# A change to a kernel

A Trainium2 kernel in Tile. Each change is traced through the code before it is run; then its result is given, and at the end why.

## The inputs

From the reference program:

~~~python
D_MODEL = 1024
BATCH = 1
SEQ = 256
DEPTH = 2
DEC_BATCH = 8
DEC_SEQ = 4
PAST_LEN = 2048
PAGE_SIZE = 128
CHUNK = 64
BR_W = D_MODEL // 2
N_BRANCH = 3
M_HEADS = 4
M_HD = BR_W // M_HEADS
M_W = M_HEADS * M_HD
G_HEADS = 4
G_DK = BR_W // (2 * G_HEADS)
G_DV = BR_W // G_HEADS
G_KW = G_HEADS * G_DK
G_VW = G_HEADS * G_DV
G_RANK = 16
G_TAU = 16.0
S_HD = 64
S_HEADS = BR_W // S_HD
S_W = S_HEADS * S_HD
S_GROUPS = 2
S_HG = S_HEADS // S_GROUPS
S_STATE = 64
S_CONV = 4
S_XBC = S_W + 2 * S_GROUPS * S_STATE
P_HEADS = 8
P_NKEYS = 128
P_EXPERTS = P_NKEYS * P_NKEYS
P_QDIM = 256
P_HALF = P_QDIM // 2
P_TOPK = 16
P_BLOCK = 128
DN_ALPHA = (2.0 * DEPTH) ** 0.25
DN_BETA = (8.0 * DEPTH) ** -0.25
EPS = 1e-5
IN_SIZES = (M_W, M_W, M_W, M_W, M_HEADS, M_HEADS,
            G_KW, G_KW, G_VW, G_VW, G_RANK,
            S_W, S_XBC, S_HEADS,
            N_BRANCH * D_MODEL)
IN_W = sum(IN_SIZES)
kernel_name = 'hybrid_mlstm_gla_ssd_peer_step'
~~~

The reference program's inputs, by name, type and shape:

~~~text
x_prompt: float32 [1, 256, 1024]
x_sample: float32 [8, 4, 1024]
state_mlstm_C: float32 [2, 8, 4, 128, 128]
state_mlstm_n: float32 [2, 8, 4, 128]
state_mlstm_m: float32 [2, 8, 4]
state_gla_S: float32 [2, 8, 4, 64, 128]
state_ssm_h: float32 [2, 8, 8, 64, 64]
state_conv: float32 [2, 8, 3, 768]
w_in: float32 [2, 1024, 7968]
m_i_bias: float32 [2, 4]
m_f_bias: float32 [2, 4]
m_norm: float32 [2, 512]
g_a_up: float32 [2, 16, 256]
g_a_bias: float32 [2, 256]
g_norm: float32 [2, 512]
s_conv_w: float32 [2, 4, 768]
s_conv_b: float32 [2, 768]
s_dt_bias: float32 [2, 8]
s_A_log: float32 [2, 8]
s_D: float32 [2, 8]
s_norm: float32 [2, 512]
w_branch: float32 [2, 3, 512, 1024]
w_out: float32 [2, 1024, 1024]
ln1_g: float32 [2, 1024]
ln1_b: float32 [2, 1024]
p_wq: float32 [2, 1024, 2048]
p_keys: float32 [2, 8, 2, 128, 128]
p_u: float32 [2, 16384, 1024]
p_v: float32 [2, 16384, 1024]
ln2_g: float32 [2, 1024]
ln2_b: float32 [2, 1024]
~~~

## The kernel

This version passes the check below. Parts that the changes do not touch are left out, as marked.

~~~python
import math
from contextlib import ExitStack
import concourse.bass as bass
import concourse.tile as tile
from concourse import mybir
F32 = mybir.dt.float32
F32R = mybir.dt.float32r
BF16 = mybir.dt.bfloat16
F16 = mybir.dt.float16
I32 = mybir.dt.int32
I16 = mybir.dt.int16
U8 = mybir.dt.uint8
U32 = mybir.dt.uint32
AF = mybir.ActivationFunctionType
OP = mybir.AluOpType
AX = mybir.AxisListType
PSUM = bass.MemoryType.PSUM
DEPTH = 2
T = 288
TP = 256
SEGS = ((0, 128), (128, 128), (256, 32))
NEG = -1.0e30
ALPHA = (2.0 * DEPTH) ** 0.25
EPS = 1e-5
J1 = 100
NGATE = 12
NW2 = 12
NROW = 8
NS2 = 4
NST = 6
NRAW, NHI = 3, 4
SIGP = 3
STEPS = 80
SIGM = 4
SIGS = 6
START = 12
TINY = 3
NO = 2
NG = 8
NB = 16
NGB = 4
XPRE = (3, 7)
PEX = 6
RU = (0.25, 0.5, 1.05)
GS = 2.0 ** 15
RATE = (24, 30, 18, 6, 24, 14, 12)
PC = {}
# ... lines 48 to 50 left out
    PC[_name] = _n
    _n += _w
NPC = _n
C_SMALL, C_XBC, C_MQ, C_MK, C_MV, C_GQK, C_GV, C_SZ, C_MO, C_GR, C_GATE = 0, 1, 7, 11, 15, 19, 23, 27, 31, 35, 39
BRANCHES = (2, 0, 1)
def bc(ap, shape):
    return ap.to_broadcast(shape)
class Kernel:
    def __init__(self, tc, I, O, stop=None, dbg=None):
        self.tc, self.nc, self.I, self.O, self.stop, self.dbg = tc, tc.nc, I, O, stop, dbg
        nc = self.nc
        self.pe, self.ve, self.ac, self.gp, self.sy = nc.tensor, nc.vector, nc.scalar, nc.gpsimd, nc.sync
    def dump(self, name, ap):
        if self.dbg is not None and name in self.dbg:
            self.sy.dma_start(self.dbg[name], ap)
    def ps_pj(self, name):
        return self.psum.tile([128, 512], F32, tag="pj", name=name, bufs=2)
    def ps_rc(self, name):
        return self.psum.tile([128, 512], F32, tag="rc", name=name, bufs=6)
    def build(self):
        tc = self.tc
        with ExitStack() as ctx:
            self.manual = ctx.enter_context(ExitStack())
            self.cpool = ctx.enter_context(tc.tile_pool(name="const", bufs=1))
            self.stream = ctx.enter_context(tc.tile_pool(name="stream", bufs=2))
            self.keep = ctx.enter_context(tc.tile_pool(name="keep", bufs=1))
            self.psum = ctx.enter_context(tc.tile_pool(name="psum", bufs=1, space=PSUM))
            with tc.tile_pool(name="ctmp", bufs=1) as self.ctmp:
                self.constants()
            self.xT = self.keep.tile([128, 8, T], F32, name="xT")
            self.operands()
            for L in range(DEPTH):
                self.L = L
                self.layer()
                if self.stop is not None and self.stop[1] == L:
                    return
            for k in range(8):
                self.sy.dma_start(self.O["y"][:, k], self.xT[:, k])
    def operands(self):
        self.xh = self.keep.tile([128, 8, T], F32R, tag="xh", name="xh")
        self.xl = self.keep.tile([128, 8, T], F32R, tag="xl", name="xl")
    def constants(self):
        ve, gp = self.ve, self.gp
        def const(shape, dt, name):
            t = self.cpool.tile(shape, dt, name=name)
            setattr(self, name, t)
            return t
        def temp(shape, dt, name):
            return self.ctmp.tile(shape, dt, name=name)
        jp = temp([128, 128], I32, "jp")
        gp.iota(jp, pattern=[[1, 128]], base=0, channel_multiplier=-1)
        ident = const([128, 128], F32, "ident")
        ve.tensor_scalar(ident, jp, 0.0, None, op0=OP.is_equal)
        negm = const([128, 128], F32, "negm")
        ve.tensor_scalar(negm, jp, 0.0, NEG, op0=OP.is_lt, op1=OP.mult)
# ... lines 106 to 119 left out
    def constants2(self):
        ve, gp, ident, negm = self.ve, self.gp, self.ident, self.negm
        def temp(shape, dt, name):
            return self.mx.tile(shape, dt, tag="w5", name=name, bufs=8)
        tj = temp([128, 128], I32, "tj")
        gp.iota(tj, pattern=[[1, 128]], base=0, channel_multiplier=0)
        si = temp([128, 1], I32, "si")
        gp.iota(si, pattern=[[0, 1]], base=0, channel_multiplier=1)
# ... lines 128 to 131 left out
        ve.tensor_scalar(ts, si, 31, None, op0=OP.bitwise_and)
        ve.tensor_scalar(ts, ts, 2, None, op0=OP.logical_shift_right)
# ... lines 134 to 136 left out
        ve.tensor_scalar(ti, tj, 2, None, op0=OP.logical_shift_right)
        ve.tensor_scalar(ta, ti, tf, NEG, op0=OP.not_equal, op1=OP.mult)
# ... lines 139 to 144 left out
        ve.tensor_scalar(aident, ident, ALPHA, None, op0=OP.mult)
        sel32 = self.sel32
        ve.tensor_copy(tf, si)
        ve.tensor_scalar(ta, tj, tf, None, op0=OP.subtract)
        ve.tensor_copy(ti, ta)
        ve.tensor_scalar(ti, ti, 31, None, op0=OP.bitwise_and)
# ... lines 151 to 161 left out
    def constants3(self):
        gp, mx = self.gp, self.mx
        rm = self.rm = mx.tile([128, T], F32, tag="rm", name="rm")
        gp.memset(rm, 1.0)
        rb = self.rb = mx.tile([4, T], F32, tag="rb", name="rb")
# ... lines 167 to 170 left out
        selg = self.selg = mx.tile([8, 4, 128], F32, tag="selg", name="selg")
        for g in range(2):
            gp.tensor_copy(selg[:, :, g * 64:(g + 1) * 64],
                           bc(self.ident[:8, 4 * g:4 * g + 4].unsqueeze(2), [8, 4, 64]))
    def split(self, r, hi, lo, eng=None):
        self.ac.activation(hi, r, AF.Copy)
        (eng or self.ve).tensor_tensor(lo, r, hi.bitcast(F32), op=OP.subtract)
    def load(self, src):
        r = self.stream.tile([128, 8, 128], F32, tag="raw", name="raw", bufs=NRAW)
        self.sy.dma_start(r, src)
        return r
    def hilo(self, r, half, eng=None):
        p = self.stream.tile([128, 8, 128], F32R, tag="hl", name="hl", bufs=NHI)
        hi, lo = p[:, :4], p[:, 4:]
        self.split(r[:, 4 * half:4 * half + 4], hi, lo, eng)
        return hi, lo
    def whole(self, r, eng=None):
        hi, lo = (self.stream.tile([128, 8, 128], F32R, tag="hl", name="hl", bufs=NHI) for _ in range(2))
        self.split(r, hi, lo, eng)
        return hi, lo
    def prefetch(self, srcs, n):
        self.ahead = [(self.load(src), [None, None]) for src in srcs]
        for r, parts in self.ahead[:n]:
            parts[:] = [self.hilo(r, h) for h in range(2)]
    def presplit(self, half):
        r, parts = self.ahead[0]
        parts[half] = self.hilo(r, half, self.gp)
    def weights(self, src, eng=None):
        r, parts = self.ahead.pop(0) if self.ahead else (self.load(src), [None, None])
        if not any(parts):
            hi, lo = self.whole(r, eng)
            return [hi[:, k] for k in range(8)], [lo[:, k] for k in range(8)]
        parts = [parts[i] or self.hilo(r, i) for i in range(2)]
        return [[parts[k // 4][i][:, k % 4] for k in range(8)] for i in range(2)]
    def proj(self, src, name, n=T, eng=None):
        wh, wl = self.weights(src, eng)
        ps = self.ps_pj(name)[:, :n]
        for k in range(8):
            self.pe.matmul(ps, wh[k], self.xh[:, k, :n], start=(k == 0), stop=False)
            self.pe.matmul(ps, wh[k], self.xl[:, k, :n], start=False, stop=False)
        for k in range(8):
            self.pe.matmul(ps, wl[k], self.xh[:, k, :n], start=False, stop=(k == 7))
        return ps
    def pc(self, name, i=0, lo=0, hi=128):
        return self.par[lo:hi, PC[name] + i:PC[name] + i + 1]
    def layer(self):
        tc, L, I = self.tc, self.L, self.I
# ... lines 218 to 224 left out
        self.par = self.pars[L]
        with tc.tile_pool(name="mix", bufs=1) as self.mx:
# ... lines 227 to 233 left out
    def params(self, L):
        if L == 0:
            self.pars = {}
        self.pars[L] = self.keep.tile([128, NPC], F32, tag="par", name="par", bufs=2)
        self.gp.dma_start(self.pars[L], self.I["par"][L])
    def add(self, src, operands, dones):
        self.jobs += [(src, operands[i], dones[i]) for i in range(2)]
    def add_x(self, src, xh, xl, done):
        self.add(src, [[(xh[:, 4 * i + k], xl[:, 4 * i + k]) for k in range(4)] for i in range(2)], (None, done))
    def add_z(self, j, done):
        self.add_x(self.I["win"][self.L, j], self.xh, self.xl, done)
    def feed(self):
# ... lines 246 to 251 left out
        ps = None
        while True:
# ... lines 254 to 264 left out
            if first:
                ps = self.ps_pj("pz")[:, :T]
            for m, (xh, xl) in enumerate(operands):
                last = m == 3 and done is not None
                self.pe.matmul(ps, hi[:, m], xh, start=(first and m == 0), stop=False)
                yield 1
                self.pe.matmul(ps, hi[:, m], xl, start=False, stop=False)
                yield 1
                self.pe.matmul(ps, lo[:, m], xh, start=False, stop=last)
                if last:
                    done(ps)
                    ps = None
# ... lines 277 to 279 left out
            self.fed = k // 2
    def leave(self):
        self.ahead = [(self.raws[i], [self.parts.get(2 * i + h) for h in range(2)])
                      for i in sorted(self.raws) if i >= self.last]
    def pump(self, n):
        for _ in range(n):
            if next(self.feeder) == 0:
                return False
        return True
    def until(self, job):
        while not (job() if callable(job) else self.fed >= job):
            assert self.pump(1)
    def all_gates(self, n):
        return all((n, o) in self.gates for o in range(8))
    def exp_ln(self):
        self.ac.add_instruction(mybir.InstLoadActFuncSet(name=self.nc.get_next_instruction_name(), act_func_set_id=6))
    def z4(self, name, dt=F32, tag=None):
        return self.mx.tile([128, 4, T], dt, tag=tag or name, name=name)
    def w2(self, name, n=128):
        if n == 128:
            return self.mx.tile([128, 512], F32, tag="w2", name=name, bufs=NW2)
        return self.mx.tile([128, 128], F32, tag="w5", name=name, bufs=8)
    def stack(self, name, x, width, left):
        t = self.mx.tile([128, 512], F32R, tag="w2", name=name, bufs=NW2)[:, :width]
        self.ac.activation(t[0:32], x, AF.Copy)
        i, j = (32, 64) if left else (64, 32)
        self.ac.activation(t[j:j + 32], x, AF.Copy)
        self.ve.tensor_tensor(t[i:i + 32], x, t[0:32].bitcast(F32), op=OP.subtract)
        return t
    def masked(self, t, h, bh):
        vm = self.mx.tile([128, 512], F32R, tag="w2", name="vm", bufs=NW2).rearrange("p (b d) -> p b d", d=128)
        for b in range(4):
            self.ac.activation(vm[:96, b], t[:96, h * 128:(h + 1) * 128].bitcast(F32), AF.Copy,
                               scale=self.bm8[:96, 4 * bh + b:4 * bh + b + 1])
        return vm
    def st2(self, name, shape, src):
        t = self.mx.tile(shape, F32, tag="st2", name=name, bufs=NST)
        self.sy.dma_start(t, src)
        return t
    def row(self, name, p):
        return self.mx.tile([p, T], F32, tag="row", name=name, bufs=NROW)
    def mixers(self):
        ve, ac, pe, L, I, mx = self.ve, self.ac, self.pe, self.L, self.I, self.mx
        self.jobs, self.fed = [], 0
        self.feeder = self.feed()
        NXP = 3 + TP + 56
        xp = []
        for half in range(2):
            t = mx.tile([128, 3, NXP], F32, tag=f"mixed{half}", name=f"xp{half}")
# ... lines 329 to 331 left out
        cst = mx.tile([128, 6, 8, 3], F32, tag="cst", name="cst")
        self.gp.dma_start(cst, I["conv"][L])
        self.constants3()
        self.xs = [mx.tile([128, T], F32, tag="xs", name="xs", bufs=5) for _ in range(4)]
        self.bcs = mx.tile([128, 2, T], F32, tag="bc", name="bcs")
# ... lines 337 to 339 left out
        self.ss = mx.tile([128, 4, T], F32, tag="sg4", name="ss", bufs=3)
# ... lines 341 to 344 left out
        for base, dst, scale in ((C_MQ, self.q, 128 ** -0.5), (C_MK, self.k, 1.0), (C_MV, self.v, 1.0)):
            for h in range(4):
                self.add_z(base + h, lambda ps, d=dst[:, h], s=scale: ac.activation(d, ps, AF.Copy, scale=s))
        self.gqk, self.gv = self.z4("gqk"), self.z4("gv")
# ... lines 349 to 354 left out
        self.so = mx.tile([128, 4, T], F32, tag="sg4", name="so", bufs=3)
# ... lines 356 to 387 left out
    def add_gates(self, i, j):
        for i in range(i, j):
            n, o = divmod(i, 8)
            def done(ps, n=n, o=o):
                g = self.gates[n, o] = self.mx.tile([128, T], F32, tag="gate", name="gate", bufs=NGATE)
                self.gate(ps, g)
            done.n = n
            self.add_z(C_GATE + i, done)
    def gate(self, ps, dst, kind=None):
        self.ac.activation(dst, ps, AF.Sigmoid if self.sig else AF.Copy)
        if not self.sig:
            self.raw_gates.append((dst, kind))
    def gate_r(self, ps, i):
        if i == 0:
            self.sr = self.mx.tile([128, 4, T], F32, tag="sg4", name="sr", bufs=3)
        self.ac.activation(self.sr[:, i], ps, AF.Copy)
        self.sr_done = i == 3
    def sigmoids(self, n, kinds=(None, "so")):
        while any(k in kinds for _, k in self.raw_gates):
            i = [k in kinds for _, k in self.raw_gates].index(True)
            g, _ = self.raw_gates.pop(i)
            self.ac.activation(g, g, AF.Sigmoid)
            self.pump(n)
# ... lines 411 to 423 left out
    def mix(self, ps, n, o):
        ve, mo, g = self.ve, self.mixed[o // 4][:, o % 4], self.gates[n, o]
        if n == 0:
            ve.tensor_tensor(mo, ps, g, op=OP.mult)
        else:
            ve.tensor_tensor(g, ps, g, op=OP.mult)
            ve.tensor_tensor(mo, mo, g, op=OP.add)
        if n == 2:
            self.dump(f"mixed{self.L}_{o}", mo)
            for i in [o - 1] * (o > 0) + [7] * (o == 7):
                self.split(self.mixed[i // 4][:, i % 4], self.mh[:, i], self.ml[:, i])
    def rows(self, ps):
        ve, ac = self.ve, self.ac
        z0 = self.row("z0", 128)
        ac.activation(z0, ps, AF.Identity, bias=self.pc("zb"))
        u0 = self.row("u0", 128)
        ac.activation(u0, z0, AF.Abs)
        ac.activation(u0, u0, AF.Exp, scale=-1.0)
        ac.activation(u0, u0, AF.Ln, bias=1.0)
# ... lines 443 to 450 left out
    def convolve(self, ps, c):
        ve, ac = self.ve, self.ac
# ... lines 453 to 455 left out
        NO = TP + 56
# ... lines 457 to 462 left out
        def late():
            ex = self.w2("cvx")[:, :NO]
            ac.activation(ex, cv, AF.Sigmoid)
            x = self.xs[c] if c < 4 else self.bcs[:, c - 4]
            ve.tensor_tensor(x[:, :TP], cv[:, :TP], ex[:, :TP], op=OP.mult)
            s = lambda a: a[:, TP:].rearrange("p (b r) -> p b r", r=7)[:, :, 3:7]
            ve.tensor_tensor(x[:, TP:].rearrange("p (b r) -> p b r", r=4), s(cv), s(ex), op=OP.mult)
        self.late = late
    def ssd(self):
        ve, ac, gp, pe, L, I, O, mx = self.ve, self.ac, self.gp, self.pe, self.L, self.I, self.O, self.mx
        act4, act2, dt = self.xs, self.bcs, self.dt
        if self.dbg:
            for i in range(4):
                self.dump(f"act{L}_{i}", act4[i])
        acol = mx.tile([8, 1], F32, tag="acol", name="acol")
        ac.activation(acol, self.pc("alog", 0, 0, 8), AF.Exp)
        rs = mx.tile([128, T], F32, tag="rs", name="rs", bufs=2)
        ve.memset(rs, 0.0)
        ve.tensor_copy(rs[0:8], dt)
        da = self.row("da", 8)
        ve.tensor_scalar(da, dt, acol, -1.0, op0=OP.mult, op1=OP.mult)
        lam = self.row("lam", 8)
        ve.tensor_tensor_scan(lam, self.rm[:8], da, 0.0, op0=OP.mult, op1=OP.add)
        ve.tensor_scalar(rs[32:40], lam, -1.0, None, op0=OP.mult)
        dl = self.row("dl", 8)
        for c0, c in ((0, 128), (TP, 4)):
            c1 = TP if c0 == 0 else T
            v = lam[:, c0:c1].rearrange("p (n t) -> p n t", t=c)
            ve.tensor_tensor(dl[:, c0:c1].rearrange("p (n t) -> p n t", t=c),
                             bc(v[:, :, c - 1:c], [8, (c1 - c0) // c, c]), v, op=OP.subtract)
        ac.activation(rs[64:72], dl, AF.Exp)
        hP = mx.tile([128, 4, 64], F32, tag="hP", name="hP")
        ys = act4
        self.pump(START)
        yield 1
        for sg, (c0, n) in enumerate(SEGS):
            cols = slice(c0, c0 + n)
            smp = sg == 2
            if sg == 1:
                cso = mx.tile([128, 6, 9, 3], F32, tag="cso", name="cso")
# ... lines 503 to 513 left out
            col = mx.tile([128, 128], F32, tag="col", name="col", bufs=3)
# ... lines 515 to 522 left out
            if smp:
                bt = [mx.tile([32, 4, 128], F32, tag="st2", name="bt", bufs=NST) for _ in range(2)]
# ... lines 525 to 527 left out
            else:
                bt = mx.tile([128, 128], F32, tag="bt", name="bt", bufs=2)
# ... lines 530 to 643 left out
        hi, lo = self.z4("bsh", F32R), []
        for i in range(4):
            lo.append(mx.tile([128, T], F32R, tag="xs", name="bsl", bufs=5))
# ... lines 647 to 651 left out
    def mlstm(self):
        ve, ac, gp, pe, L, I, O, mx = self.ve, self.ac, self.gp, self.pe, self.L, self.I, self.O, self.mx
        q, k, v = self.q, self.k, self.v
        nS = mx.tile([128, 4, 8], F32, tag="nS", name="nS")
        gp.dma_start(nS, I["n"][L])
        mS = mx.tile([4, 8], F32, tag="mS", name="mS")
# ... lines 658 to 662 left out
        ve.tensor_tensor(c, li, b, op=OP.subtract)
        rs = mx.tile([128, T], F32, tag="rs", name="rs", bufs=2)
        ve.memset(rs, 0.0)
        ve.tensor_copy(rs[0:4], c)
        M = lf
        ve.tensor_tensor_scan(M, self.rb, c, 0.0, op0=OP.add, op1=OP.max)
        mp = mx.tile([4, 10], F32, tag="mp", name="mp")
# ... lines 670 to 678 left out
        ve.tensor_tensor(m, b, M, op=OP.add)
        ex = mx.tile([4, 2 * T + 10], F32, tag="ex", name="ex")
# ... lines 681 to 691 left out
        mo = mx.tile([4, 9], F32, tag="mo", name="mo")
# ... lines 693 to 701 left out
        ec = mx.tile([128, 4, 10], F32, tag="ec", name="ec")
        ac.activation(ec, pec, AF.Copy)
        CP = mx.tile([128, 4, 128], F32, tag="CP", name="CP")
        nP = mx.tile([128, 4], F32, tag="nP", name="nP")
        hm = q
        for sg, (c0, n) in enumerate(SEGS):
# ... lines 708 to 712 left out
            if smp:
                CS = {}
                def load(u):
                    h, bh = divmod(u, 2)
                    CS[u] = self.st2("CS", [128, 4, 128], I["C"][L][:, h, 4 * bh:4 * bh + 4])
                def mask(u):
                    h, bh = divmod(u, 2)
                    return self.masked(vst, h, bh)
# ... lines 721 to 724 left out
            col = mx.tile([128, 128], F32, tag="col", name="col", bufs=3)
# ... lines 726 to 743 left out
            if smp:
                vm = mask(0)
                wgm = mx.tile([32, 4, 8], F32, tag="wgm", name="wgm")
# ... lines 747 to 803 left out
            if smp:
                yield 1
                for u in range(8):
# ... lines 807 to 809 left out
                    S = CS[u]
# ... lines 811 to 866 left out
        hi, lo = self.z4("bmh", F32R, "mk"), self.z4("bml", F32R, "mv")
# ... lines 868 to 887 left out
    def gla(self):
        ve, ac, gp, pe, L, I, O, mx = self.ve, self.ac, self.gp, self.pe, self.L, self.I, self.O, self.mx
        gau = mx.tile([16, 256], F32, tag="gau", name="gau")
        gp.dma_start(gau, I["gau"][L])
        s2 = lambda name: mx.tile([128, 2, T], F32, tag="s2", name=name, bufs=NS2)
# ... lines 893 to 906 left out
        TAU = 1.0 / 16.0
        q, k = qk[:, 0:2], qk[:, 2:4]
        att = [self.w2(f"att{s}").rearrange("p (h t) -> p h t", t=128) for s in range(2)]
        att.append(mx.tile([32, 4, 32], F32, tag="att2", name="att2"))
        def scores(lhs, rhs, sg):
            c0, n = SEGS[sg]
            pa = [self.ps_rc(f"pa{h2}")[:, :2 * n].rearrange("p (h t) -> p h t", t=n) for h2 in range(2)]
            for h in range(4):
                r, hp = slice(64 * (h % 2), 64 * (h % 2) + 64), h // 2
                pe.matmul(pa[h % 2][:n, hp], lhs[r, hp, c0:c0 + n], rhs[r, hp, c0:c0 + n], start=True, stop=True)
            return pa
# ... lines 918 to 923 left out
        def decayed(l):
            B = 1 << l
            nt = T if l < 2 else TP
            X = s2("X")
# ... lines 928 to 939 left out
        for l in range(7):
# ... lines 941 to 943 left out
            else:
                QE = s2("QE")
                ac.activation(QE, lam, AF.Exp, scale=TAU)
                ends = mx.tile([128, 2, 10], F32, tag="ends", name="ends")
                ve.tensor_copy(ends[:, :, 0:2], lam[:, :, 127:TP:128])
                ve.tensor_copy(ends[:, :, 2:], lam[:, :, TP + 3::4])
                KE = lam
                for c0, c1, n, e in ((0, TP, 128, ends[:, :, 0:2]), (TP, T, 4, ends[:, :, 2:])):
                    a = lambda x: x[:, :, c0:c1].rearrange("p h (n t) -> p h n t", t=n)
                    ve.tensor_tensor(a(KE), bc(e.unsqueeze(3), [128, 2, (c1 - c0) // n, n]), a(lam), op=OP.subtract)
                ac.activation(KE, KE, AF.Exp, scale=TAU)
                el = mx.tile([128, 2, 8], F32, tag="el", name="el")
                ve.tensor_copy(el, QE[:, :, TP + 3::4])
                elc = mx.tile([128, 2], F32, tag="elc", name="elc")
                ve.tensor_copy(elc, QE[:, :, TP - 1])
                ve.tensor_tensor(QE, QE, q, op=OP.mult)
                QS = mx.tile([128, 2, 2, 32], F32, tag="QS", name="QS")
# ... lines 961 to 963 left out
            yield 1
            for sg, (c0, n) in enumerate(SEGS):
                if c0 < nt:
                    pa = scores(X, X, sg)
                    for h2 in range(2):
                        ve.copy_predicated(att[sg][:n, h2::2], bc(self.masks[:n, None, l, :n], [n, 2, n]), pa[h2][:n])
        yield 1
        SP = mx.tile([128, 2, 128], F32, tag="SP", name="SP")
        hg = v
        for sg, (c0, n) in enumerate(SEGS):
# ... lines 974 to 976 left out
            if smp:
                SS = {}
                def load(u):
                    hp, bh = divmod(u, 2)
                    SS[u] = self.st2("SS", [128, 4, 128], I["S"][L][:, hp, 4 * bh:4 * bh + 4])
                def mask(h, bh):
                    return self.masked(vst, h, bh)
# ... lines 984 to 988 left out
            vt = self.w2("vt")
            ac.activation(vt[:n], pv[:n], AF.Copy)
            pk = self.ps_rc("pk")
            for hp in range(2):
                pe.transpose(pk[:n, hp * 128:(hp + 1) * 128], KE[:, hp, cols], self.ident)
            kt = self.w2("kt")
            ac.activation(kt[:n, :256], pk[:n, :256], AF.Copy)
            if smp:
                kst = self.stack("kst", pk[:32, :256], 256, True)
                own = self.w2("own")[:, :256].rearrange("p (g k) -> p g k", k=128)
                gp.memset(own, 0.0)
                kz = mx.tile([128, 2, 2, 128], F32R, tag="w2", name="kz", bufs=NW2)
# ... lines 1001 to 1018 left out
            if smp:
                for u in range(4):
# ... lines 1021 to 1023 left out
                    S = SS[u]
# ... lines 1025 to 1065 left out
        hi, lo = self.z4("bgh", F32R, "gqk"), self.z4("bgl", F32R, "mq")
        for i in range(6):
# ... lines 1068 to 1072 left out
            if i > 1:
                ve.tensor_tensor(lo[:, i - 2], hg[:, i - 2], hi[:, i - 2].bitcast(F32), op=OP.subtract)
            yield 1
        self.sigmoids(SIGM)
        self.until(lambda: self.all_gates(2))
        self.mh = self.keep.tile([128, 8, T], F32R, tag="xh", name="mh")
        self.ml = self.keep.tile([128, 8, T], F32R, tag="xl", name="ml")
        self.branch(2, hi, [lo[:, i] for i in range(4)])
        self.ending()
    def silu(self, ps, dst):
        if self.late:
            self.late()
            self.late = None
        ex = self.row("sx", 128)
        self.ac.activation(ex, ps, AF.Sigmoid)
        self.ve.tensor_tensor(dst, ps, ex, op=OP.mult)
    def rsqrt(self, dst, x, count, temp, n=128, between=()):
        ve, ac = self.ve, self.ac
        v, q = temp(), temp()
        ac.activation(dst, x, AF.Ln, bias=self.epsc[:n, 0:1], scale=1.0 / count)
        ac.activation(dst, dst, AF.Exp, scale=-0.5, bias=self.lnhalf[:n, 0:1])
        ve.tensor_scalar(v, x, -1.0 / count, -EPS, op0=OP.mult, op1=OP.add)
        for f in between:
            f()
        ac.activation(q, dst, AF.Square, scale=2.0)
        ve.tensor_tensor(v, v, q, op=OP.mult)
        ve.scalar_tensor_tensor(dst, v, 3.0, dst, op0=OP.add, op1=OP.mult)
    def ending(self):
        ve, gp, L, I, xT = self.ve, self.gp, self.L, self.I, self.xT
        self.psum6 = self.row("psum6", 128)
        def out(ps, o):
            ve.scalar_tensor_tensor(xT[:, o], xT[:, o], ALPHA, ps, op0=OP.mult, op1=OP.add)
            self.ended = o == 7
            if 0 < o < 6:
                ve.tensor_tensor(self.psum6, xT[:, 0] if o == 1 else self.psum6, xT[:, o], op=OP.add)
        for o in range(8):
            self.add_x(I["wout"][L, o], self.mh, self.ml, lambda ps, o=o: out(ps, o))
        self.last = len(self.jobs) // 2
        for m in range(4):
            self.jobs += [(I["wq"][L, m], None, None)] * 2
    def merge(self):
        ve, ac, gp, pe, xT = self.ve, self.ac, self.gp, self.pe, self.xT
        self.until(self.last - 1)
        self.exp_ln()
        pm1 = self.ps_rc("pm1")[:, :T]
        pe.matmul(pm1, self.ones, self.psum6, start=True, stop=True)
        pvar, pm2 = self.ps_rc("pvar")[:, :T], self.ps_rc("pm2")[:, :T]
        sq = {}
        def centre(o):
            ve.scalar_tensor_tensor(xT[:, o], pm1, -1.0 / 768, xT[:, o], op0=OP.mult, op1=OP.add)
            sq[o] = self.w2("sqn")[:, :T]
            ac.activation(sq[o], xT[:, o], AF.Square)
        def add_up(o):
            pe.matmul(pvar, self.ones, sq[o], start=(o == 0), stop=(o == 7))
            if o > 5:
                pe.matmul(pm2, self.ones, xT[:, o], start=(o == 6), stop=(o == 7))
        self.pump(5)
        for o in range(7):
            centre(o)
            self.pump(2)
            if o > 1:
                add_up(o - 2)
        while not self.ended:
            self.pump(1)
        centre(7)
        for o in range(5, 8):
            add_up(o)
        m = self.row("mun", 128)
        ac.activation(m, pm2, AF.Copy, scale=1.0 / 1024)
        v = self.row("vn", 128)
        ac.activation(v, pm2, AF.Square, scale=1.0 / 1024)
        ve.scalar_tensor_tensor(v, pvar, 1.0 / 1024, v, op0=OP.mult, op1=OP.subtract)
        rstd = self.row("rsn", 128)
        for o in range(4, 8):
            gp.tensor_tensor(xT[:, o], xT[:, o], m, op=OP.subtract)
        self.rsqrt(rstd, v, 1, lambda: self.w2("nt")[:, :T], between=[
            lambda o=o: ve.tensor_tensor(xT[:, o], xT[:, o], m, op=OP.subtract) for o in range(4)])
        self.xh = self.keep.tile([128, 8, T], F32R, tag="xh", name="hh")
        self.xl = self.keep.tile([128, 8, T], F32R, tag="xl", name="hl")
        for o in range(9):
            if o < 8:
                ve.tensor_tensor(xT[:, o], xT[:, o], rstd, op=OP.mult)
                for y in (self.xh[:, o], xT[:, o]):
                    ac.activation(y, xT[:, o], AF.Identity, bias=self.pc("l1b", o), scale=self.pc("l1g", o))
            if o:
                ve.tensor_tensor(self.xl[:, o - 1], xT[:, o - 1], self.xh[:, o - 1].bitcast(F32), op=OP.subtract)
        self.leave()
        self.dump(f"h1{self.L}", xT)
    def peer(self):
        tc = self.tc
        with tc.tile_pool(name="pk", bufs=1) as self.pk:
            with tc.tile_pool(name="wa", bufs=1) as wa:
                self.WA = wa.tile([128, J1, TP], F32, name="WA")
                self.alloc_picks()
                self.jdone = self.tdone = 0
                with tc.tile_pool(name="tk", bufs=1) as self.tk:
                    due = 0.0
                    for self.phase in self.routing():
                        due += RU[self.phase]
                        if self.jdone < min(J1, int(due)):
                            self.u_tile()
                    self.phase = None
                with tc.tile_pool(name="wb", bufs=1) as wb:
                    self.WB = wb.tile([128, 128 - J1, TP], F32, name="WB")
                    with tc.tile_pool(name="gw", bufs=1) as self.gw:
                        j0 = self.jdone
                        while self.tdone < TP or self.jdone < 128:
                            if self.tdone < TP:
                                self.gate_weights()
                            while self.jdone < 128 and (self.jdone - j0) * TP < (128 - j0) * self.tdone:
                                self.u_tile()
                    with tc.tile_pool(name="ww", bufs=1) as self.ww:
                        self.manual.enter_context(tc.manual_schedule())
                        self.experts()
    def alloc_picks(self):
        pk = self.pk
        self.pd, self.pu, self.pg = (pk.tile([128, 2, TP], F16, name=n) for n in ("pd", "pu", "pg"))
        self.iota_lo = pk.tile([128, NB // 2, 16, 2], F16, name="iota_lo")
        self.iota_hi = pk.tile([128, NB // 2, 8, 2], F16, name="iota_hi")
        self.ve.tensor_copy(self.iota_lo, bc(self.iota16[:, None, :, None], [128, NB // 2, 16, 2]))
        self.ve.tensor_scalar(self.iota_hi, self.iota_lo[:, :, :8], 16.0, None, op0=OP.mult)
        self.se = pk.tile([128, 32], I32, name="se")
        self.sv = pk.tile([128, 32], I32, name="sv")
        self.sg = pk.tile([128, 32], F32, name="sg")
        self.sd = pk.tile([128, 32], F32, name="sd")
    def slot(self, j):
        return self.WA[:, j] if j < J1 else self.WB[:, j - J1]
    def routing(self):
        ve, ac, sy, pe, L, I, tk = self.ve, self.ac, self.sy, self.pe, self.L, self.I, self.tk
        val = [tk.tile([128, 8 if s < 2 else 2, 2, 16], F32, name=f"val{s}") for s in range(3)]
        idx = [tk.tile([128, 8 if s < 2 else 2, 2, 16], U32, name=f"idx{s}") for s in range(3)]
        def top16(src, n, v, i, w):
            ve.max(v[:, 0:8], src)
            ve.max_index(i[:, 0:8], v[:, 0:8], src)
            tmp = tk.tile([128, w], F32, tag="tmp", name="tmp", bufs=2)
            ve.match_replace(tmp, v[:, 0:8], src, -3.0e38)
            ve.max(v[:, 8:16], tmp)
            ve.max_index(i[:, 8:16], v[:, 8:16], tmp)
        pss = self.ps_rc("pss").rearrange("p (m k) -> p m k", k=128)
        for grp in range(2):
            qT = tk.tile([128, 8, T], F32, tag="qT", name="qT")
            keys = self.load(I["keys"][L, grp])
            for m in range(8):
                ac.activation(qT[:, m], self.proj(I["wq"][L, 8 * grp + m], "pq"), AF.Copy)
            banks = []
            for t in range(2):
                for half in range(2):
                    p = self.ps_rc("psc").rearrange("p (m k) -> p m k", k=128)
                    for m in range(4):
                        pe.matmul(p[:, m], qT[:, 4 * half + m, t * 128:(t + 1) * 128], keys[:, 4 * half + m],
                                  start=True, stop=True)
                    banks.append((t, half, p))
            for s2 in range(2):
                s = 2 * grp + s2
                for m in range(4):
                    pe.matmul(pss[32 * s:32 * s + 32, m], qT[:, 4 * s2 + m, TP:], keys[:, 4 * s2 + m],
                              start=True, stop=True)
            for t, half, p in banks:
                for m in range(4):
                    h, j = divmod(8 * grp + 4 * half + m, 2)
                    top16(p[:, m], 128, val[t][:, h, j], idx[t][:, h, j], 128)
                    yield 0
# ... lines 1235 to 1238 left out
        for s in range(3):
            H = 8 if s < 2 else 2
            v, ix = val[s], idx[s]
            cand = tk.tile([128, H, 80], F32, tag="cand", name="cand")
            s0, s1 = v[:, :, 0], v[:, :, 1]
            a0 = 0
            for g, (na, nbb) in enumerate(((1, 16), (1, 16), (2, 8), (4, 4), (8, 2))):
                ve.tensor_tensor(cand[:, :, 16 * g:16 * g + 16].rearrange("p h (a b) -> p h a b", b=nbb),
                                 bc(s0[:, :, a0:a0 + na].unsqueeze(3), [128, H, na, nbb]),
                                 bc(s1[:, :, None, 0:nbb], [128, H, na, nbb]), op=OP.add)
                a0 += na
            top = tk.tile([128, H, 16], F32, name=f"top{s}")
            pos = tk.tile([128, H, 16], U32, name=f"pos{s}")
# ... lines 1252 to 1255 left out
        for s in range(3):
            H, ix = 8 if s < 2 else 2, idx[s]
            (tops, pos), top = picks[s], tk.tile([128, H, 16], F32, tag="tope", name="tope")
            ve.tensor_tensor(top, tops, bc(tops[:, :, 0:1], [128, H, 16]), op=OP.subtract)
            ac.activation(top, top, AF.Exp)
            z = tk.tile([128, H], F32, tag="z", name="z")
# ... lines 1262 to 1267 left out
            it = lambda n: tk.tile([128, H, 16], I32, tag="it", name=n, bufs=5)
# ... lines 1269 to 1286 left out
            for w_, place in ((0, aq), (1, bq)):
                pf = tk.tile([128, H, 16], BF16, tag="pf", name="pf")
                ve.tensor_copy(pf, place)
                kf = tk.tile([128, H, 16], BF16, tag="kf", name="kf")
                ve.tensor_copy(kf, ix[:, :, w_])
                res = tk.tile([128, H, 16], F32, tag=f"res{w_}", name=f"res{w_}")
                for h0 in range(0, H, 2):
                    eq = tk.tile([128, 2, 16, 16], BF16, tag="eq", name="eq", bufs=2)
# ... lines 1295 to 1300 left out
            if s < 2:
                tt = slice(s * 128, (s + 1) * 128)
                keys = tk.tile([128, 2, 128], F32, tag="keys", name="keys")
                ki = tk.tile([128, 2, 128], I32, tag="ki", name="ki")
# ... lines 1305 to 1320 left out
    def u_tile(self):
        ac, j, t = self.ac, self.jdone, self.tdone
        self.jdone += 1
        ps = self.proj(self.I["ut"][self.L, j], "pu", TP, self.gp if self.phase in (0, 1) else None)
        w = self.slot(j)
        if t < TP:
            ac.activation(w[:, t:], ps[:, t:], AF.Gelu)
        if t:
            ge = self.gw.tile([128, TP], F32, tag="ge", name="ge", bufs=2)
            ac.activation(ge[:, :t], ps[:, :t], AF.Gelu)
            self.ve.tensor_tensor(w[:, :t], w[:, :t], ge[:, :t], op=OP.mult)
    def digits(self, t0):
        ve, gw = self.ve, self.gw
        tt = slice(t0, t0 + NB)
        n = NB // 2
        hi = gw.tile([128, 2, n, 8, 2], F16, tag="dhi", name="dhi")
        lo = gw.tile([128, n, 16, 2], F16, tag="dlo", name="dlo")
        ones = gw.tile([128, n, 16, 2], I16, tag="dones", name="dones")
        gd = gw.tile([128, n, 2, 8, 2], F16, tag="dgd", name="dgd")
# ... lines 1340 to 1348 left out
    def gate_weights(self):
        ve, ac, pe = self.ve, self.ac, self.pe
# ... lines 1351 to 1353 left out
        hi, lo, gd, ones = self.dig
        self.tdone += NG
        P = NG // 2
        oi = self.gw.tile([128, P, 8, 16, 2], F16, tag="oi", name="oi", bufs=NO)
        oj = self.gw.tile([128, P, 16, 16, 2], F16, tag="oj", name="oj", bufs=NO)
# ... lines 1359 to 1381 left out
    def experts(self):
        pe, I, L, pk = self.pe, self.I, self.L, self.pk
# ... lines 1384 to 1388 left out
        def part(j):
            wh = self.ww.tile([128, TP], F32R, tag="wh", name="wh", bufs=2)
            wl = self.ww.tile([128, TP], F32R, tag="wl", name="wl", bufs=2)
            self.split(self.slot(j), wh, wl)
            hi, lo = self.whole(self.load(I["v"][L, j].rearrange("p (a b) -> p a b", b=128)))
            return wh, wl, [[a[:, 4 * d:4 * d + 4].rearrange("p a b -> p (a b)") for a in (hi, lo)] for d in range(2)]
        def passes(t, d, wh, wl, x, order=(0, 1, 2), last=False):
            hf, lf = x[d]
            for n in order:
                lhs, rhs = ((wh, hf), (wl, hf), (wh, lf))[n]
                pe.matmul(acc[t][d], lhs[:, 128 * t:128 * t + 128], rhs, start=False, stop=last and n == 2,
                          skip_group_check=True)
# ... lines 1401 to 1409 left out
        for _ in work:
            pass
        w = [part(j) for j in (126, 127)]
        last = L == DEPTH - 1
# ... lines 1414 to 1431 left out
        ps = self.turned(y[0], 128)
# ... lines 1433 to 1438 left out
        ps = self.turned(y[1], 128)
# ... lines 1440 to 1445 left out
    def residual(self, acc, c0, n):
        for k in range(8):
            self.pe.matmul(acc[k // 4][:n, (k % 4) * 128:(k % 4) * 128 + 128], self.xT[:, k, c0:c0 + n], self.aident,
                           start=k % 4 == 0, stop=False, skip_group_check=True)
    def moment(self, acc, d, n):
        if d == 0:
            self.st = self.pk.tile([128, 2, 6], F32, tag="st", name="st", bufs=2)
        self.ve.bn_stats(self.st[:n, d], acc[d][:n])
    def moments(self, acc, n, first=0):
        for d in range(first, 2):
            self.moment(acc, d, n)
        mv = self.pk.tile([128, 2], F32, tag="mv", name="mv", bufs=2)
        self.ve.bn_aggr(mv[:n], self.st[:n])
        return self.st, mv
    def deviation(self, st, n, between=()):
        rs = self.pk.tile([128, 1], F32, tag="rs", name="rs", bufs=2)
        self.rsqrt(rs[:n], st[1][:n, 1:2], 1, lambda: self.pk.tile([128, 1], F32, tag="nt", name="nt", bufs=4)[:n],
                   n, between)
        return rs
    def normalise(self, y, acc, mv, rs, n):
        nb = self.pk.tile([128, 1], F32, tag="nt", name="nb", bufs=4)
        self.ve.scalar_tensor_tensor(nb[:n], mv[:n, 0:1], -1.0, rs[:n], op0=OP.mult, op1=OP.mult)
        self.ac.activation(y[:n, :512], acc[0][:n], AF.Identity, bias=nb[:n], scale=rs[:n])
        self.ve.tensor_scalar(y[:n, 512:], acc[1][:n], mv[:n, 0:1], rs[:n], op0=OP.subtract, op1=OP.mult)
    def turned(self, y, n):
        ps = []
        for d in range(4 if n > 32 else 2):
            p = (self.ps_pj if d < 2 else self.ps_rc)("pty")
            for i in range(2 if n > 32 else 4):
                c = d % 2 + 2 * i + d // 2 * 4
                ps.append((c, p[:, i * n:(i + 1) * n]))
                self.pe.transpose(ps[-1][1], y[:n, c * 128:(c + 1) * 128], self.ident[:n, :n])
        return [x for _, x in sorted(ps, key=lambda x: x[0])]
    def back_block(self, ps, c, k):
        if k % 2:
            self.ve.tensor_scalar(self.xT[:, k, c], ps[k], self.pc("l2g", k), self.pc("l2b", k), op0=OP.mult, op1=OP.add)
        else:
            self.ac.activation(self.xT[:, k, c], ps[k], AF.Identity, bias=self.pc("l2b", k), scale=self.pc("l2g", k))
    def back(self, ps, c0, n, odd):
        for k in range(odd, 8, 2):
            self.back_block(ps, slice(c0, c0 + n), k)
    def back_split(self, ps, c0, n):
        c = slice(c0, c0 + n)
        for k in range(9):
            if k < 8:
                self.back_block(ps, c, k)
                self.ac.activation(self.xh[:, k, c], self.xT[:, k, c], AF.Copy)
            if k:
                self.ve.tensor_tensor(self.xl[:, k - 1, c], self.xT[:, k - 1, c], self.xh[:, k - 1, c].bitcast(F32),
                                      op=OP.subtract)
    def next_parts(self, c0, n):
        c = slice(c0, c0 + n)
        for d in range(2):
            k = slice(4 * d, 4 * d + 4)
            self.ac.activation(self.xh[:, k, c], self.xT[:, k, c], AF.Copy)
            self.gp.tensor_tensor(self.xl[:, k, c], self.xT[:, k, c], self.xh[:, k, c].bitcast(F32), op=OP.subtract)
    def gather(self, g, src, ix, r):
        self.gp.indirect_dma_start(out=g, out_offset=None, in_=src,
                                   in_offset=bass.IndirectOffsetOnAxis(ap=ix[:, r:r + 1], axis=0))
    def sample_experts(self):
        ve, ac, pe, L, I, pk = self.ve, self.ac, self.pe, self.L, self.I, self.pk
        bufs = [self.keep.tile([128, 2, 1024], F32, tag="xh", name="gbuf"), self.ww.tile([128, 2, 1024], F32, name="gbuf2")]
        rows = lambda r: bufs[r // 2 % 2][:, r % 2]
        aux = self.keep.tile([128, 2, 1024], F32, tag="xl", name="aux")
# ... lines 1510 to 1529 left out
        ve.tensor_tensor(self.sd, self.sd, self.sg, op=OP.mult)
# ... lines 1531 to 1551 left out
        ps = self.turned(y, 32)
# ... lines 1553 to 1559 left out
def _layout(a):
# ... lines 1561 to 1578 left out
    big = np.concatenate([small, col["sxbc"], col["mq"], col["mk"], col["mv"], col["gq"], col["gk"], col["gv"],
                          col["sz"], col["mo"], col["gr"], *(col["gate"][:, :, 1024 * n:1024 * n + 1024] for n in BRANCHES)], 2)
    def tiles(m):
        n = m.shape[2] // 128
        return c(m.reshape(DEPTH, 8, 128, n, 128).transpose(0, 3, 2, 1, 4))
# ... lines 1584 to 1587 left out
    out["wq"] = tiles(a["p_wq"])
# ... lines 1589 to 1592 left out
    par = np.zeros((DEPTH, 128, NPC), w.dtype)
# ... lines 1594 to 1616 left out
_OUTS = {
# ... lines 1618 to 1623 left out
def _unlayout(o):
    import numpy as np
    c = np.ascontiguousarray
    y = o["y"].transpose(1, 0, 2).reshape(1024, T).T
    gS = lambda s, b: s.reshape(DEPTH, 2, 64, 2, b, 128).transpose(0, 4, 3, 1, 2, 5).reshape(DEPTH, b, 4, 64, 128)
    gh = lambda s, b: s.reshape(DEPTH, 2, 64, b, 4, 64).transpose(0, 3, 1, 4, 5, 2).reshape(DEPTH, b, 8, 64, 64)
    return tuple(c(t) for t in (
        y[:TP].reshape(1, TP, 1024), y[TP:].reshape(8, 4, 1024),
        o["pC"].transpose(0, 2, 3, 1)[:, None], o["pn"].transpose(0, 2, 1)[:, None], o["pm"].transpose(0, 2, 1),
        gS(o["pS"], 1), gh(o["ph"], 1), o["pconv"].transpose(0, 3, 2, 1).reshape(DEPTH, 1, 3, 768),
        o["sC"].transpose(0, 3, 2, 4, 1), o["sn"].transpose(0, 3, 2, 1), o["sm"].transpose(0, 2, 1),
        gS(o["sS"], 8), gh(o["sh"], 8), o["sconv"].transpose(0, 3, 4, 2, 1).reshape(DEPTH, 8, 3, 768)))
def kernel(**inputs):
# ... lines 1637 to 1641 left out
    feed, I, O = {}, {}, {}
    for name, a in arrays.items():
        feed["in_" + name] = a
        I[name] = nc.dram_tensor("in_" + name, a.shape, mybir.dt.from_np(a.dtype), kind="ExternalInput").ap()
    for name, shape in _OUTS.items():
        O[name] = nc.dram_tensor("out_" + name, shape, F32, kind="ExternalOutput").ap()
# ... lines 1648 to 1651 left out
TCARGS = dict(schedule_with_timeline_sim=True)
~~~

## The check

Each version is built for the chip and then run in the instruction-level simulator with its race detector on. The run must end, and the outputs must be finite and agree with the reference within bounds. A version can fail by a data race, a semaphore race, a deadlock, NaN or inf, wrong values, a read of memory that it has not written, or a refusal by the build. The simulator fills memory that was never written with NaN and refuses most reads of bytes that still belong to an earlier tile. Tile gives a tile its slot at its first write; tiles of one tag take their slots in the order in which the code first writes them, while other ready work may be reordered; a deadlock over slots is found when the kernel is built. The race detector takes semaphore waits and drains, with what follows from them, as order. Queue order serves between TensorE's matmuls and transposes, except in the row-tile case below; on another engine it does not order a compute instruction's write after an earlier compute instruction's read, whatever the distance. It also counts as data races, when nothing orders them, two engines on one PSUM bank and 32-partition quadrant, reads included; two matmuls from different row tiles of one tiling mode into one bank and quadrant; and two Pool instructions in which different Q7 cores both read or both write the same 16 partitions, the cores being counted from each operand's start partition. A wait on an engine's compute instruction covers its earlier compute instructions. Most reads of SBUF or PSUM bytes last written under another tensor's name are refused, padding included.

## Change 1, to the kernel above

~~~diff
--- before.py
+++ after.py
@@ -293,8 +293,8 @@
         return all((n, o) in self.gates for o in range(8))
     def exp_ln(self):
         self.ac.add_instruction(mybir.InstLoadActFuncSet(name=self.nc.get_next_instruction_name(), act_func_set_id=6))
-    def z4(self, name, dt=F32, tag=None):
-        return self.mx.tile([128, 4, T], dt, tag=tag or name, name=name)
+    def z4(self, name, dt=F32, tag=None, n=T):
+        return self.mx.tile([128, 4, T + 2], dt, tag=tag or name, name=name)[:, :, :n]
     def w2(self, name, n=128):
         if n == 128:
             return self.mx.tile([128, 512], F32, tag="w2", name=name, bufs=NW2)
@@ -491,7 +491,7 @@
             ve.tensor_tensor(dl[:, c0:c1].rearrange("p (n t) -> p n t", t=c),
                              bc(v[:, :, c - 1:c], [8, (c1 - c0) // c, c]), v, op=OP.subtract)
         ac.activation(rs[64:72], dl, AF.Exp)
-        hP = mx.tile([128, 4, 64], F32, tag="hP", name="hP")
+        hP = mx.tile([128, 4, 64], F32, tag="state", name="hP")
         ys = act4
         self.pump(START)
         yield 1
@@ -968,7 +968,7 @@
                     for h2 in range(2):
                         ve.copy_predicated(att[sg][:n, h2::2], bc(self.masks[:n, None, l, :n], [n, 2, n]), pa[h2][:n])
         yield 1
-        SP = mx.tile([128, 2, 128], F32, tag="SP", name="SP")
+        SP = mx.tile([128, 2, 128], F32, tag="state", name="SP")
         hg = v
         for sg, (c0, n) in enumerate(SEGS):
             cols = slice(c0, c0 + n)
@@ -1099,65 +1099,106 @@
         ve.scalar_tensor_tensor(dst, v, 3.0, dst, op0=OP.add, op1=OP.mult)
     def ending(self):
         ve, gp, L, I, xT = self.ve, self.gp, self.L, self.I, self.xT
-        self.psum6 = self.row("psum6", 128)
+        self.psum5 = self.row("psum5", 128)
         def out(ps, o):
             ve.scalar_tensor_tensor(xT[:, o], xT[:, o], ALPHA, ps, op0=OP.mult, op1=OP.add)
             self.ended = o == 7
-            if 0 < o < 6:
-                ve.tensor_tensor(self.psum6, xT[:, 0] if o == 1 else self.psum6, xT[:, o], op=OP.add)
+            if 0 < o < 5:
+                ve.tensor_tensor(self.psum5, xT[:, 0] if o == 1 else self.psum5, xT[:, o], op=OP.add)
         for o in range(8):
             self.add_x(I["wout"][L, o], self.mh, self.ml, lambda ps, o=o: out(ps, o))
         self.last = len(self.jobs) // 2
         for m in range(4):
             self.jobs += [(I["wq"][L, m], None, None)] * 2
     def merge(self):
-        ve, ac, gp, pe, xT = self.ve, self.ac, self.gp, self.pe, self.xT
-        self.until(self.last - 1)
+        ve, ac, pe, L, I, xT = self.ve, self.ac, self.pe, self.L, self.I, self.xT
+        ch = [self.z4(f"ch{d}", F32R, t, T + 2) for d, t in enumerate(("mk", "mv"))]
+        cl = [self.z4(f"cl{d}", F32R, t, T + 2) for d, t in enumerate(("bsh", "gv"))]
+        gb = self.par[:, PC["l1g"]:PC["l1g"] + 16].rearrange("p (w k) -> p k w", k=8)
+        for d in range(2):
+            self.split(gb[:, 4 * d:4 * d + 4], ch[d][:, :, T:], cl[d][:, :, T:])
+        first = self.last - 8
+        self.until(first + 5)
         self.exp_ln()
         pm1 = self.ps_rc("pm1")[:, :T]
-        pe.matmul(pm1, self.ones, self.psum6, start=True, stop=True)
+        pe.matmul(pm1, self.ones, self.psum5, start=True, stop=True)
         pvar, pm2 = self.ps_rc("pvar")[:, :T], self.ps_rc("pm2")[:, :T]
         sq = {}
         def centre(o):
-            ve.scalar_tensor_tensor(xT[:, o], pm1, -1.0 / 768, xT[:, o], op0=OP.mult, op1=OP.add)
+            ve.scalar_tensor_tensor(xT[:, o], pm1, -1.0 / 640, xT[:, o], op0=OP.mult, op1=OP.add)
             sq[o] = self.w2("sqn")[:, :T]
             ac.activation(sq[o], xT[:, o], AF.Square)
+            hi = ch[o // 4][:, o % 4, :T]
+            ac.activation(hi, xT[:, o], AF.Copy, scale=self.pc("l1g", o))
+            ve.scalar_tensor_tensor(cl[o // 4][:, o % 4, :T], xT[:, o], self.pc("l1g", o), hi.bitcast(F32),
+                                    op0=OP.mult, op1=OP.subtract)
         def add_up(o):
             pe.matmul(pvar, self.ones, sq[o], start=(o == 0), stop=(o == 7))
-            if o > 5:
-                pe.matmul(pm2, self.ones, xT[:, o], start=(o == 6), stop=(o == 7))
+            if o > 4:
+                pe.matmul(pm2, self.ones, xT[:, o], start=(o == 5), stop=(o == 7))
         self.pump(5)
         for o in range(7):
+            self.until(first + o + 1)
             centre(o)
-            self.pump(2)
+            self.pump(4)
             if o > 1:
                 add_up(o - 2)
         while not self.ended:
             self.pump(1)
         centre(7)
-        for o in range(5, 8):
-            add_up(o)
-        m = self.row("mun", 128)
+        self.leave()
+        self.early = []
+        def tiles(ms, between={}):
+            w = [self.weights(I["wq"][L, m]) for m in ms]
+            ps = [self.ps_rc("pq")[:, :T + 2] for _ in w]
+            self.early += ps
+            for k in range(8):
+                for (wh, wl), p in zip(w, ps):
+                    hi, lo = ch[k // 4][:, k % 4], cl[k // 4][:, k % 4]
+                    pe.matmul(p, wh[k], hi, start=(k == 0), stop=False)
+                    pe.matmul(p, wh[k], lo, start=False, stop=False)
+                    pe.matmul(p, wl[k], hi, start=False, stop=(k == 7))
+                if k in between:
+                    add_up(between[k])
+        tiles((0, 1), {0: 5, 1: 6, 2: 7})
+        m, v = self.row("mun", 128), self.row("vn", 128)
+        rstd = self.row("rsn", 128)
+        self.early_norm = pm2, pvar
+        ac.activation(v, pm2, AF.Square, scale=1.0 / 1024)
         ac.activation(m, pm2, AF.Copy, scale=1.0 / 1024)
-        v = self.row("vn", 128)
-        ac.activation(v, pm2, AF.Square, scale=1.0 / 1024)
         ve.scalar_tensor_tensor(v, pvar, 1.0 / 1024, v, op0=OP.mult, op1=OP.subtract)
-        rstd = self.row("rsn", 128)
-        for o in range(4, 8):
-            gp.tensor_tensor(xT[:, o], xT[:, o], m, op=OP.subtract)
-        self.rsqrt(rstd, v, 1, lambda: self.w2("nt")[:, :T], between=[
-            lambda o=o: ve.tensor_tensor(xT[:, o], xT[:, o], m, op=OP.subtract) for o in range(4)])
+        def off_mean(o):
+            ve.tensor_tensor(xT[:, o], xT[:, o], m, op=OP.subtract)
+        self.rsqrt(rstd, v, 1, lambda: self.w2("nt")[:, :T], between=[lambda o=o: off_mean(o) for o in range(5)])
+        for j in (2, 3):
+            tiles((j,))
+        ac.activation(pvar, rstd, AF.Copy)
         self.xh = self.keep.tile([128, 8, T], F32R, tag="xh", name="hh")
         self.xl = self.keep.tile([128, 8, T], F32R, tag="xl", name="hl")
-        for o in range(9):
+        for o in range(10):
             if o < 8:
+                if o > 4:
+                    off_mean(o)
                 ve.tensor_tensor(xT[:, o], xT[:, o], rstd, op=OP.mult)
-                for y in (self.xh[:, o], xT[:, o]):
-                    ac.activation(y, xT[:, o], AF.Identity, bias=self.pc("l1b", o), scale=self.pc("l1g", o))
-            if o:
-                ve.tensor_tensor(self.xl[:, o - 1], xT[:, o - 1], self.xh[:, o - 1].bitcast(F32), op=OP.subtract)
-        self.leave()
+                ac.activation(self.xh[:, o], xT[:, o], AF.Identity, bias=self.pc("l1b", o), scale=self.pc("l1g", o))
+            if 0 < o < 9:
+                g, b = self.pc("l1g", o - 1), self.pc("l1b", o - 1)
+                if o > 5:
+                    ac.activation(xT[:, o - 1], xT[:, o - 1], AF.Identity, bias=b, scale=g)
+                else:
+                    ve.tensor_scalar(xT[:, o - 1], xT[:, o - 1], g, b, op0=OP.mult, op1=OP.add)
+            if o > 1:
+                ve.tensor_tensor(self.xl[:, o - 2], xT[:, o - 2], self.xh[:, o - 2].bitcast(F32), op=OP.subtract)
         self.dump(f"h1{self.L}", xT)
+    def finish_early(self, q, j):
+        ps, (pm2, rstd) = self.early[j], self.early_norm
+        c = self.tk.tile([128, 2], F32, tag="egb", name="egb", bufs=2)
+        self.ac.activation(c, ps[:, T:T + 2], AF.Copy)
+        t = self.tk.tile([128, T], F32, tag="eq4", name="eq4", bufs=2)
+        self.ve.tensor_scalar(t, pm2, c[:, 0:1], 1.0 / 1024, op0=OP.mult, op1=OP.mult)
+        self.ve.tensor_tensor(t, ps[:, :T], t, op=OP.subtract)
+        self.ve.tensor_tensor(t, t, rstd, op=OP.mult)
+        self.ac.activation(q, t, AF.Identity, bias=c[:, 1:2])
     def peer(self):
         tc = self.tc
         with tc.tile_pool(name="pk", bufs=1) as self.pk:
@@ -1213,7 +1254,10 @@
             qT = tk.tile([128, 8, T], F32, tag="qT", name="qT")
             keys = self.load(I["keys"][L, grp])
             for m in range(8):
-                ac.activation(qT[:, m], self.proj(I["wq"][L, 8 * grp + m], "pq"), AF.Copy)
+                if 8 * grp + m < len(self.early):
+                    self.finish_early(qT[:, m], m)
+                else:
+                    ac.activation(qT[:, m], self.proj(I["wq"][L, 8 * grp + m], "pq"), AF.Copy)
             banks = []
             for t in range(2):
                 for half in range(2):
~~~

### Trace

1. Hunks in order.
- `z4` allocates `[128, 4, T + 2]` and returns `[:, :, :n]`, n = 288 by default. Tags include mk, mv, gqk, gv, bsh and mq.
- `hP` and `SP` share the tag "state" with one slot.
- `ending` keeps `psum5` (blocks 0..4) instead of `psum6`.
- `merge` writes `ch`/`cl` in mk, mv, bsh and gv, divides by 640, calls `until` per block, calls `leave()` early, runs four wq tiles into rc banks, parks rstd in `pvar`, and reworks the last loop.
- `finish_early` is new, with tk tags egb and eq4.
- `routing` takes the first four q tiles from `self.early`.

2. Does the widened `z4` cost space or break views? Each tag grows 2·4·4 = 32 bytes per partition. `hP` is 4·64·4 = 1024 bytes and `SP` is 2·128·4 = 1024, so sharing saves 1024 and the mix pool shrinks. Printed users index `[:, i]` or slice columns, which a view permits. A hidden user that merges the last two dims would now meet a gap; some users are in left-out lines and nothing printed does so.

3. Tag "state": could `SP` overwrite a live `hP`? `SP` takes its slot at its first write, after the release of `hP`, which follows all of its accessors. Sizes are equal. The first writes inside the segment loops and the generator order in `mixers` are left out. `hP` is allocated in ssd before its yields and `SP` late in gla, so with ssd run ahead of gla no ring forms.

4. `ch`/`cl` at the start of `merge`: `ch[0]` follows `bmh` in mk, `ch[1]` follows `bml`, `cl[0]` follows `bsh`, `cl[1]` follows gv. Branch jobs reading `bmh` might still be unfed at that point. The split then waits for them, but do they need the split? None of them reads `ch`, but under `manual_schedule` the splits of their weights would stand behind this one on ACT and DVE; likely gla's `until(lambda: self.all_gates(2))`, ahead of `merge`, has already fed them. Every `centre` use follows `until(first + 5)`, past all branch jobs. For gv, the last printed read of `hg` is the subtraction in gla, before `ending`. No cycle appears.

5. Columns T and T+1: `gb` is 16 columns seen as [128, 8, 2]; `split(gb[:, 4*d:4*d+4], ch[d][:, :, T:], ...)` has matching [128, 4, 2] shapes. ACT writes F32R and DVE writes F32R, so the matmul operands are produced in the rounded dtype. Column T is l1g and T+1 is l1b provided l1b sits right after l1g; the table is in left-out lines.

6. Does block o exist when `centre(o)` reads it? `last` counts pairs, first = last − 8. `until(first + 5)` with `fed = k // 2` means pair first+4 finished, whether k is counted before or after the increment, so psum5 holds blocks 0..4.
- o = 0: `until(first + 1)` is already true.
- o = 5: `until(first + 6)` ensures block 5 is out.
- o = 6: `until(first + 7)`, then pump(4), inside the 24 matmuls of block 7.
- Then `while not self.ended` gives block 7 before `centre(7)`.
The new `until` replaces the earlier whole wait correctly.

7. Statistics: pm1/640 is the mean over five blocks. After centring, blocks 0..4 sum to zero, so the total is the sum over 5, 6, 7. `add_up` has `o > 4`, start at 5, stop at 7. The loop adds 0..4 (o = 2..6), and `{0: 5, 1: 6, 2: 7}` adds the rest. pvar starts at 0 and stops at 7. Then v = pvar/1024 − (pm2/1024)², correct.

8. Weight slots: `leave()` comes after `ended`, so raws from index last stay in order. `tiles((0, 1))` holds two weights; each is two "hl" tiles, by `hilo` halves or by `whole`. That is four, and NHI = 4. Is a fifth needed before release? The matmuls of both finish without another hl tile; m = 2 then takes freed slots, m = 3 likewise. If the feeder had already split part of m = 2, five would be live, but four slots and in-order splitting (the feeder's lookahead is left out) limit it to parts of m = 0 and 1 plus what `weights` fills. An empty `ahead` falls back to `load`. Raw has three slots, freed by the splits.

9. rc banks: pm1, pvar, pm2, pq0..3 make seven against six. pm1's last reader is `centre(7)`, before `tiles`, so pq3 can take that bank. The remaining six live until `finish_early`. Does routing write an rc tile before that? `pss` is only called for; its first write and those of `psc` come after the m loop, where m = 0..3 finish the early tiles and m = 4..7 use pj. `u_tile` uses pj too. No slot ring.

10. PSUM groups: 290 columns of fp32 are 1160 bytes, under 2 KiB, so one bank. The interleaved groups pq0, pq1, pvar, pm2 are in separate tiles, hence banks, and the Trainium skill's warning that a second `first_mm` in one bank clears the first group's bits does not apply.

11. Algebra of `finish_early`: ps = Wᵀ(g·xc), c0 = Wᵀg, c1 = Wᵀb. t = pm2·c0/1024, then ps − t, times rstd, plus c1. With x̂ = (xc − m)·rstd·g + b this is exactly Wᵀx̂. `ch` is taken before `off_mean`, so the mean is subtracted once.

12. Operand legality: `ac.activation(pvar, rstd, AF.Copy)` is a 4-byte ACT write to PSUM, after the DVE read of pvar, which Tile orders on the tile. Each DVE op in `finish_early` has one PSUM tensor: pm2, then ps, then rstd (pvar), with t in SBUF. The skill says two PSUM tensor inputs would read the second as zeros; that case is absent. A [P,1] scalar with an immediate is legal, as in the `da` line. GpSimd no longer takes part in the normalisation.

13. Last loop, o = 0..9. o = 0: multiply block 0 by rstd, xh[0]. o = 1: block 1, then xT[0]·g+b on DVE after ACT's read of xT[0], a tracked order. o = 5: off_mean(5), multiply, xT[4] on DVE. o = 9: xl[7]. Blocks 0..4 lose the mean in `between`, 5..7 here: once each. xh covers 0..7, xT 0..7, xl 0..7. The tags xh/xl wait for the last wout readers of mh/ml.

14. tk space: egb is two 8-byte tiles (padded), eq4 two of 1152 bytes. Whether eq4 already exists is in left-out lines; the total cannot be formed. qT[:, 0..3] is written by `finish_early`, 4..7 by `proj`: all written before the score matmuls.

15. Weighing: no certain fault was found. The riskiest access is rc/hl slot reuse across `merge` and `routing`; it is closed by `if 8 * grp + m < len(self.early)` running ahead of any new rc write and by NHI = 4. What remains is hidden: the order of l1g/l1b, the tk total and hidden `z4` views. Forecast: the version should pass.

Verdict before the run: it passes the check (chance of passing: 77 in 100).

### Result

The version passed the check. It also gave the right result on a Trainium2 chip.

## Why change 1 passed

A near version was refused by the build:

~~~text
ValueError: Not enough space for pool "mix" with 148.46875 kb per partition, max_allocated=0 in MemoryType.SB. There was 146.59375 kb per partition left
  Pool allocated at kernel.py:226
  line 1693, in kernel: Kernel(tc, I, O).build()
  line 72, in build: with ExitStack() as ctx:
~~~

From that version to this one:

~~~diff
--- before.py
+++ after.py
@@ -492,5 +492,5 @@
                              bc(v[:, :, c - 1:c], [8, (c1 - c0) // c, c]), v, op=OP.subtract)
         ac.activation(rs[64:72], dl, AF.Exp)
-        hP = mx.tile([128, 4, 64], F32, tag="hP", name="hP")
+        hP = mx.tile([128, 4, 64], F32, tag="state", name="hP")
         ys = act4
         self.pump(START)
@@ -969,5 +969,5 @@
                         ve.copy_predicated(att[sg][:n, h2::2], bc(self.masks[:n, None, l, :n], [n, 2, n]), pa[h2][:n])
         yield 1
-        SP = mx.tile([128, 2, 128], F32, tag="SP", name="SP")
+        SP = mx.tile([128, 2, 128], F32, tag="state", name="SP")
         hg = v
         for sg, (c0, n) in enumerate(SEGS):
@@ -1162,8 +1162,7 @@
                     add_up(between[k])
         tiles((0, 1), {0: 5, 1: 6, 2: 7})
-        m = self.keep.tile([128, T], F32, name="mun", tag="mun")
-        v = self.row("vn", 128)
-        rstd = self.keep.tile([128, T], F32, name="rsn", tag="rsn")
-        self.early_norm = m, rstd
+        m, v = self.row("mun", 128), self.row("vn", 128)
+        rstd = self.row("rsn", 128)
+        self.early_norm = pm2, pvar
         ac.activation(v, pm2, AF.Square, scale=1.0 / 1024)
         ac.activation(m, pm2, AF.Copy, scale=1.0 / 1024)
@@ -1174,4 +1173,5 @@
         for j in (2, 3):
             tiles((j,))
+        ac.activation(pvar, rstd, AF.Copy)
         self.xh = self.keep.tile([128, 8, T], F32R, tag="xh", name="hh")
         self.xl = self.keep.tile([128, 8, T], F32R, tag="xl", name="hl")
@@ -1192,9 +1192,9 @@
         self.dump(f"h1{self.L}", xT)
     def finish_early(self, q, j):
-        ps, (m, rstd) = self.early[j], self.early_norm
+        ps, (pm2, rstd) = self.early[j], self.early_norm
         c = self.tk.tile([128, 2], F32, tag="egb", name="egb", bufs=2)
         self.ac.activation(c, ps[:, T:T + 2], AF.Copy)
         t = self.tk.tile([128, T], F32, tag="eq4", name="eq4", bufs=2)
-        self.ve.tensor_scalar(t, m, c[:, 0:1], None, op0=OP.mult)
+        self.ve.tensor_scalar(t, pm2, c[:, 0:1], 1.0 / 1024, op0=OP.mult, op1=OP.mult)
         self.ve.tensor_tensor(t, ps[:, :T], t, op=OP.subtract)
         self.ve.tensor_tensor(t, t, rstd, op=OP.mult)
~~~

`finish_early` runs in `routing`, apparently after "mix" has closed (the end of `layer` is left out), yet needs the mean and rstd. The near version kept both as `self.keep` tiles, "mun" and "rsn": 288·4 = 1152 bytes each, 2304 together, taken before "mix" is allocated. The build refused: 148.46875 − 146.59375 = 1.875 KiB short.

This version holds them in PSUM: `self.early_norm = pm2, pvar`, with `ac.activation(pvar, rstd, AF.Copy)` overwriting a variance already consumed. `m` and `rstd` become "row" tiles, whose slot count does not grow. By arithmetic, 2.25 KiB returns, leaving 148.84375, and the shared tag "state" takes 1024 bytes off "mix", giving 147.46875: 1.375 KiB to spare. Sharing alone would still miss by 0.875 KiB; moving alone would fit by 0.375 KiB (both not run).

The move holds because pvar, pm2 and four "pq" tiles fill exactly the six "rc" slots once pm1 is finished, and the early tiles are consumed before routing first writes "rc". The rule comes from the message: a pool must fit what earlier pools leave.

The trace in hindsight. The forecast was right. Step 2 decided space: 32 bytes more per `z4` tag against 1024 saved, while nothing new enters keep. Step 9 closed the price of the move, seven "rc" tiles in six slots. Step 15 ranked slot reuse as the riskiest place and did not name the space in "mix", which was the tight one in the near version. Steps 3, 4, 5, 6, 8 and 14 rested partly on left-out lines (`mixers`, `branch`, the parameter table, `feed`, the rest of `routing`); the pass settles the l1g/l1b order, the hidden `z4` views and the tk total for this build and these inputs, and the chip run agrees.

To carry over. When a change carries values from one pool's lifetime into a later phase, add up what a longer-lived tile takes from the pools allocated after it. If the values stay in PSUM instead, count the live tiles of that tag against its slots up to the last read.
